# A change to a kernel

A Trainium2 kernel in raw Bass. Each change is traced through the code before it is run; then its result is given, and at the end why.

## The inputs

From the reference program:

~~~python
D_MODEL = 2048
BATCH = 1
SEQ = 256
DEPTH = 2
DEC_BATCH = 8
DEC_SEQ = 1
PAST_LEN = 2048
PAGE_SIZE = 128
N_A_LAYERS = DEPTH // 2
N_B_LAYERS = DEPTH - N_A_LAYERS
DN_HEAD_DIM = 128
DN_QK_HEADS = D_MODEL // 128
DN_V_HEADS = 2 * DN_QK_HEADS
DN_KEY_DIM = DN_QK_HEADS * DN_HEAD_DIM
DN_VAL_DIM = DN_V_HEADS * DN_HEAD_DIM
DN_CONV_DIM = 2 * DN_KEY_DIM + DN_VAL_DIM
DN_CONV_W = 4
DN_CHUNK = 64
DN_IN_DIM = DN_CONV_DIM + DN_VAL_DIM + 2 * DN_V_HEADS
SWA_HEAD_DIM = 64
SWA_HEADS = D_MODEL // SWA_HEAD_DIM
SWA_KV_HEADS = SWA_HEADS // 8
SWA_GROUP = SWA_HEADS // SWA_KV_HEADS
SWA_Q_DIM = SWA_HEADS * SWA_HEAD_DIM
SWA_KV_DIM = SWA_KV_HEADS * SWA_HEAD_DIM
WINDOW = 128
ATTN_SCALE = SWA_HEAD_DIM ** -0.5
REL_BUCKETS = 32
REL_MAX_DIST = 128
D_FF = -(-8 * D_MODEL // (3 * 256)) * 256
EPS = 1e-6
kernel_name = 'yoco_gated_deltanet_swa_sink_step'
_drawn_inputs = setup_inputs
def setup_inputs(seed: int = 0) -> dict:
    key = jax.random.key(seed)
    ks = jax.random.split(key, 24)
    def nrm(k, shape, scale):
        return jax.random.normal(k, shape, jnp.float32) * scale
    D = D_MODEL
    dt = jnp.exp(jax.random.uniform(ks[11], (N_A_LAYERS, DN_V_HEADS), jnp.float32,
                                    minval=math.log(1e-3), maxval=math.log(1e-1)))
    return {
        'x_prompt': nrm(ks[0], (BATCH, SEQ, D), 1.0),
        'x_sample': nrm(ks[1], (DEC_BATCH, DEC_SEQ, D), 1.0),
        'state_delta': nrm(ks[2], (N_A_LAYERS, DEC_BATCH, DN_V_HEADS, DN_HEAD_DIM, DN_HEAD_DIM), 0.05),
        'state_conv': nrm(ks[3], (N_A_LAYERS, DEC_BATCH, DN_CONV_W - 1, DN_CONV_DIM), 1.0),
        'cache_k_win': nrm(ks[4], (DEC_BATCH, WINDOW, SWA_KV_HEADS, SWA_HEAD_DIM), 1.0),
        'cache_v_win': nrm(ks[5], (DEC_BATCH, WINDOW, SWA_KV_HEADS, SWA_HEAD_DIM), 1.0),
        'norm_mix': 1.0 + nrm(ks[6], (DEPTH, D), 0.05),
        'norm_ffn': 1.0 + nrm(ks[7], (DEPTH, D), 0.05),
        'w_in_a': nrm(ks[8], (N_A_LAYERS, D, DN_IN_DIM), D ** -0.5),
        'conv_w_a': nrm(ks[9], (N_A_LAYERS, DN_CONV_W, DN_CONV_DIM), DN_CONV_W ** -0.5),
        'a_log': jnp.log(jax.random.uniform(ks[10], (N_A_LAYERS, DN_V_HEADS), jnp.float32, minval=1.0, maxval=16.0)),
        'dt_bias': dt + jnp.log(-jnp.expm1(-dt)),
        'gnorm_a': 1.0 + nrm(ks[12], (N_A_LAYERS, DN_HEAD_DIM), 0.05),
        'w_out_a': nrm(ks[13], (N_A_LAYERS, DN_VAL_DIM, D), DN_VAL_DIM ** -0.5),
        'norm_kv': 1.0 + nrm(ks[14], (D,), 0.05),
        'w_kv': nrm(ks[15], (D, 2 * SWA_KV_DIM), D ** -0.5),
        'w_q_b': nrm(ks[16], (N_B_LAYERS, D, SWA_Q_DIM), D ** -0.5),
        'w_o_b': nrm(ks[17], (N_B_LAYERS, SWA_Q_DIM, D), SWA_Q_DIM ** -0.5),
        'sinks': nrm(ks[18], (N_B_LAYERS, SWA_HEADS), 0.5),
        'rel_bias': nrm(ks[19], (REL_BUCKETS, SWA_HEADS), 0.5),
        'w_gate_up': nrm(ks[20], (DEPTH, D, 2 * D_FF), D ** -0.5),
        'w_down': nrm(ks[21], (DEPTH, D_FF, D), D_FF ** -0.5),
        'norm_final': 1.0 + nrm(ks[22], (D,), 0.05),
    }
def setup_inputs(seed=0):
    import zlib
    import numpy as np
    out = dict(_drawn_inputs(seed))
    spreads = {}
    factors = {'sinks': 6.522}
    for name, (base, spread) in spreads.items():
        noise = np.random.default_rng([zlib.crc32(name.encode()), seed]).standard_normal(out[name].shape)
        drawn = base * np.exp(spread * noise) if base else spread * noise
        out[name] = __import__('jax').numpy.asarray(drawn.astype(out[name].dtype))
    for name, factor in factors.items():
        out[name] = (out[name] * factor).astype(out[name].dtype)
    return out
~~~

## The kernel

This version passes the check below. Parts that the changes do not touch are left out, as marked.

~~~python
from contextlib import ExitStack
import concourse.bass as bass
import numpy as np
from concourse import mybir
ALU = mybir.AluOpType
ACT = mybir.ActivationFunctionType
AX = mybir.AxisListType
F32 = mybir.dt.float32
F32R = mybir.dt.float32r
ds = bass.ds
P = 128
HP = P // 2
QP = P // 4
EPS = 1e-6
CHUNK = 128
RAW = 4
ELEMS = 1024
# ... lines 18 to 36 stand in the diff
    c = np.concatenate([c, h], axis=1)
    dist = 2 * WINDOW - 1 - np.arange(3 * WINDOW)
    exact = BUCKETS // 2
    far = exact + (np.log(np.maximum(dist, exact).astype(np.float32) / exact)
                   / np.log(np.float32(WINDOW / exact)) * (BUCKETS - exact)).astype(np.int32)
    bucket = np.where(dist < exact, dist, np.minimum(far, BUCKETS - 1))
# ... lines 43 to 49 stand in the diff
              w_gate_up, w_down, norm_final, masks_in, buckets_in,
              y_prompt, y_sample, delta_p, conv_p, kwin_p, vwin_p, delta_s, conv_s, kwin_s, vwin_s):
    D = x_prompt.shape[2]
    NP = x_prompt.shape[1]
    NB = x_sample.shape[0]
    T = NP + NB
    KT = D // P
    VH = state_delta.shape[2]
# ... lines 58 to 63 left out
    HD = cache_k.shape[3]
# ... lines 65 to 96 left out
    with ctx:
        def sb(name, shape, dt=F32, stack=ctx):
            return stack.enter_context(nc.sbuf_tensor(name, shape, dt))
        def sem(name):
            return ctx.enter_context(nc.semaphore(name))
        lower = [ctx.enter_context(nc.psum_tensor(f"bank{i}", [P, 512], F32)) for i in range(4)]
        upper = ctx.enter_context(nc.psum_tensor("upper", [P, 4, 512], F32))
        bank = lower + [upper[:, i, :] for i in range(4)]
        B = bank[4:]
# ... lines 106 to 116 stand in the diff
        h_lo = sb("h_lo", [P, KT, T], F32R)
        w_raw = sb("w_raw", [P, RAW, ELEMS])
        w_hi = sb("w_hi", [P, SPL, ELEMS], F32R)
        w_lo = sb("w_lo", [P, SPL, ELEMS], F32R)
        rstd = sb("rstd", [P, T])
        norm_sq = sb("norm_sq", [P, 2, T])
        norm_h = sb("norm_h", [P, 2, T])
        dl = ExitStack()
        with dl:
# ... lines 126 to 133 left out
            tab_eb = sd("tab_eb", [P, VH, 3])
            gc_rows = sd("gc_rows", [VH, NP])
            setup = ExitStack()
            with setup:
# ... lines 138 to 140 left out
                ba = su("ba", [VH, 8, T])
# ... lines 142 to 144 left out
                gb_pad = su("gb_pad", [VH, 2, P])
# ... lines 146 to 158 left out
            with tail:
                def st_(name, shape, dt=F32):
                    return sb(name, shape, dt, tail)
# ... lines 162 to 165 left out
                qk = st_("qk", [P, 2, T])
# ... lines 167 to 174 left out
                Pa = st_("Pa", [P, 4, HP])
# ... lines 176 to 180 left out
                Tm = st_("Tm", [P, 4, HP])
                Xm = st_("Xm", [P, 4, HP])
# ... lines 183 to 186 left out
                S1 = st_("S1", [P, 2, P])
                S2 = st_("S2", [P, 2, P])
# ... lines 189 to 203 stand in the diff
                sc_b = st_("sc_b", [P, 4])
                sc_n = st_("sc_n", [P, 2])
                sc_e = st_("sc_e", [P, 4])
                sc_eg = st_("sc_eg", [P, 2, NB])
# ... lines 208 to 214 stand in the diff
            a_hi = sb("a_hi", [P, FT, T], F32R, low)
            a_lo = sb("a_lo", [P, FT, T], F32R, low)
            x_res = sb("x_res", [P, KT, T], F32, low)
            f_pair = sb("f_pair", [P, 4, T], F32, low)
            f_gate, f_h = f_pair[:, 0:2, :], f_pair[:, 2:4, :]
            f_sq = sb("f_sq", [P, 4, T], F32, low)
            part = sb("part", [P, 4, T], F32, low)
            k_t = sb("k_t", [P, NB, 2, P], F32, low)
# ... lines 223 to 284 left out
        ba_dve = sem("ba_dve")
        tables_done = sem("tables_done")
# ... lines 287 to 323 left out
        qn_ready = sem("qn_ready")
        v_turned = sem("v_turned")
# ... lines 326 to 332 stand in the diff
        et_pre = sem("et_pre")
        et_exp = sem("et_exp")
# ... lines 335 to 345 left out
        seq_dve = sem("seq_dve")
        qdec_ready = sem("qdec_ready")
        prompt_state_stored = sem("prompt_state_stored")
        dec_padded = sem("dec_padded")
        dec_pe = sem("dec_pe")
        dec_act = sem("dec_act")
        dec_dve = sem("dec_dve")
        s_loaded = sem("decode_state_landed")
        s_stored = sem("decode_state_stored")
        outer_pe = sem("outer_pe")
        outer_dve = sem("outer_dve")
# ... lines 357 to 416 left out
        def bc(ap, dim, n):
            shape = list(ap.shape)
            return ap.unsqueeze(dim).broadcast_to(shape[:dim] + [n] + shape[dim:])
# ... lines 420 to 431 left out
        def tiles(pe, c, tl, part=None, cut=6, ends=None, own=False):
# ... lines 433 to 493 left out
        def root_act(act, k, bk=0):
            if k:
                nc.scalar.preload_act_table_set("natural_log_exp_and_others")
            nc.scalar.activation(rstd[:, :], bank[bk][:, 0:T], ACT.Ln, bias=bias_c[:, 0:1],
                                 scale=1.0 / D).then_inc(norm_ln, 1)
# ... lines 499 to 1078 left out
        def _(sp):
# ... lines 1080 to 1180 left out
            def bias_rows_in(g):
                after(sp, p_add, 8 * (g - 1))
                rows = bias_tiles[4 * g:4 * g + 4, :, :]
                src = bass.AP(rows.tensor, rows.offset + WINDOW - 1,
                              [[3 * WINDOW - 1, P], [P * 3 * WINDOW, 4], [1, 2 * WINDOW]])
                sp.dma_start(bias[:, g % 2, :, :], src).then_inc(bias_in, 16)
# ... lines 1187 to 1206 left out
        def _(pool):
            pool.memset(bias_c[:, 0:1], EPS).then_inc(consts_set, 1)
            pool.memset(bias_c[:, 1:2], EPS * EPS * P).then_inc(consts_set, 1)
            pool.memset(gb_pad[:, :, :], 0.0).then_inc(consts_set, 1)
            pool.dma_start(buckets[:, :], buckets_in).then_inc(at_in, 16)
# ... lines 1212 to 1218 stand in the diff
            pool.wait_ge(at_brow, 1)
            pool.dma_start(bias_rows, brow[:, :]).then_inc(at_bst, 16)
            def cached_rows(g):
                after(pool, silu_done, 2 * g)
                after(pool, dec_padded, 5 * g)
                pool.tensor_copy(cacc[:, :, NP:T], prevconv[:, ds(g, 1), :, :]).then_inc(pool_prev, 1)
            def stage(G):
                after(pool, outer_dve, 16 * G)
                pool.tensor_copy(sc_n[:, :], tab_neg[:, ds(2 * G, 2)]).then_inc(staged, 1)
                pool.tensor_copy(sc_eg[:, :, :], row_eg[:, ds(2 * G, 2), :]).then_inc(staged, 1)
                pool.tensor_copy(sc_eb[:, :, :], tab_eb[:, ds(2 * G, 2), :]).then_inc(staged, 1)
# ... lines 1230 to 1238 left out
            def first_inverse(G):
                pool.wait_ge(inv_dve, 15 * G + 1)
                pool.tensor_tensor(Um[:, 0:2, :], bc(ident_h, 1, 2), PaT[:, 0:2, :], ALU.subtract).then_inc(um_ready, 1)
                for b in range(2):
                    at, to = slice(HP * b, HP * (b + 1)), slice(HP * (1 - b), HP * (2 - b))
                    pool.wait_ge(um_ready, 3 * G + (1 + b))
                    pool.tensor_tensor(Um[to, 2:4, :], bc(ident_h[at, :], 1, 2), PaT[at, 2:4, :], ALU.subtract
                                       ).then_inc(um_ready, 1)
# ... lines 1247 to 1265 stand in the diff
                pool.wait_ge(ba_act, 7)
                pool.dma_start(gc_dram, gc_rows[:, :]).then_inc(gc_out, 16)
                pool.wait_ge(gc_out, 16)
# ... lines 1269 to 1275 stand in the diff
            def turn(g, G):
                for j in range(12):
                    if G is not None:
                        if j == 0:
                            stage(G)
                        elif j == 1:
# ... lines 1282 to 1289 stand in the diff
                            stage_gate(g)
                        elif j == 10:
# ... lines 1292 to 1299 left out
        def _(act):
            act.dma_start(ident, masks_in[:, 0:P]).then_inc(ident_in, 16)
# ... lines 1302 to 1314 left out
            for t in range(KT):
                act.wait_ge(x_turned, t + 2)
                nc.scalar.activation(x_first[:, t, 0:NP], bank[t % 4][:, 0:NP], ACT.Copy).then_inc(x_copied, 1)
# ... lines 1318 to 1352 left out
            def write_gates(n):
# ... lines 1354 to 1367 left out
                elif n == 3:
# ... lines 1369 to 1374 left out
                    nc.scalar.activation(tab_neg[:, :], bank[7][:, VH:2 * VH], ACT.Exp).then_inc(ba_act, 1)
                else:
                    act.wait_ge(ba_pe, 4)
                    nc.scalar.activation(row_eg[:, :, :], bank[6][:, 0:VH * NB], ACT.Exp).then_inc(ba_act, 1)
                    at = VH * NB
                    nc.scalar.activation(tab_eb[:, :, 0], bank[6][:, at:at + VH], ACT.Exp).then_inc(ba_act, 1)
                    nc.scalar.activation(tab_eb[:, :, 1], bank[6][:, at + VH:at + 2 * VH], ACT.Copy).then_inc(ba_act, 1)
            def unit_copy(g, u, odd):
                first = isinstance(g, int) and g == 0 and u == 0
                act.wait_ge(w_used, 5 if first else 12 * g + (C_IN + 4 * (u + 1)))
# ... lines 1385 to 1406 left out
                for t in (2 * u, 2 * u + 1):
                    nc.scalar.activation(cacc[:, t, 0:NP], craw[:, t, 0:NP], ACT.Copy,
                                         scale=convw[:, ds(g, 1), t, 0]).then_inc(conv_tap, 1)
            def silu_qk(g, G):
                act.wait_ge(conv_out, 2 * g + 1)
                if G is not None:
# ... lines 1413 to 1419 stand in the diff
                after(act, qn_ready, g)
                nc.scalar.activation(k_sq[:, :], qk[:, 1, :], ACT.Square).then_inc(sq_ready, 1)
# ... lines 1422 to 1428 stand in the diff
                act.wait_ge(unit_copied, 3 * G + 3)
                nc.scalar.activation(zs[:, :, :], zs[:, :, :], ACT.Silu).then_inc(z_done, 1)
            def silu_v(g):
                act.wait_ge(conv_out, 2 * g + 2)
                nc.scalar.activation(vv, vv, ACT.Silu).then_inc(silu_done, 1)
                nc.scalar.preload_act_table_set("natural_log_exp_and_others")
            def early(g, n):
# ... lines 1436 to 1442 left out
                elif n == 22:
# ... lines 1444 to 1446 left out
                    nc.scalar.activation(k_sq[:, :], k_sq[:, :], ACT.Exp, scale=-0.5).then_inc(rn_ready, 1)
# ... lines 1448 to 1450 left out
            def step(G, n):
# ... lines 1452 to 1463 left out
                elif n == 5:
                    act.wait_ge(inv_pe, 12 * G + 2)
                    nc.scalar.activation(twos(Pa), pair23, ACT.Copy).then_inc(inv_act, 1)
# ... lines 1467 to 1471 left out
                elif n == 7:
                    act.wait_ge(inv_pe, 12 * G + 6)
                    nc.scalar.activation(twos(Um), pair23, ACT.Copy).then_inc(inv_act, 1)
                    for b in range(2):
                        at, to = slice(HP * b, HP * (b + 1)), slice(HP * (1 - b), HP * (2 - b))
                        m = nc.scalar.activation(Us[to, :, :], pair23[at, 1, :].rearrange("p (m n) -> p m n", m=2), ACT.Copy)
                    m.then_inc(inv_act, 1)
                elif n == 12:
                    act.wait_ge(inv_pe, 12 * G + 9)
                    for b in range(2):
                        at = slice(HP * b, HP * (b + 1))
                        m = nc.scalar.activation(UF[at, :, at], Um[at, :, :], ACT.Copy)
                    m.then_inc(inv_act, 1)
                elif n == 13:
                    act.wait_ge(inv_dve, 15 * G + 13)
                    nc.scalar.activation(Um[0:HP, 0:2, :], UF[HP:P, 0:2, HP:P], ACT.Copy).then_inc(inv_act, 1)
                    after(act, on_added, G)
                    nc.scalar.activation(q_sq[:, :], qk[:, 0, :], ACT.Square, scale=float(P * EPS ** 0.5)).then_inc(q_sq_ready, 1)
                elif n == 14:
                    act.wait_ge(inv_pe, 12 * G + 12)
                    for b in range(2):
                        m = nc.scalar.activation(UF[0:HP, 2 * b:2 * b + 2, HP:P],
                                                 B[0][HP * b:HP * (b + 1), 0:P].rearrange("p (m n) -> p m n", m=2),
# ... lines 1495 to 1511 stand in the diff
                    act.wait_ge(on_ss, G + 1)
                    for i in range(2):
                        nc.scalar.activation(sqn[:, i, :], B[i][:, 0:T], ACT.Ln, bias=bias_c[:, 1:2],
                                             scale=1.0 / P).then_inc(on_ln, 1)
                    act.wait_ge(on_ln, 2 * G + 2)
                    nc.scalar.activation(sqn[:, :, :], sqn[:, :, :], ACT.Exp, scale=-0.5).then_inc(on_rn, 1)
# ... lines 1518 to 1586 left out
        def _(pe):
# ... lines 1588 to 1621 left out
            def write_gates(n):
                if n == 0:
                    pe.wait_ge(ba_dve, 7)
                    pe.wait_ge(prev_copied, 3)
                    for q_, src in ((0, 6), (1, 1)):
                        for c in range(2):
                            at = (2 * q_ + c) * VH
                            m = nc.tensor.transpose(bank[4][:, at:at + VH], ba[:, src, c * P:(c + 1) * P], ident[0:VH, 0:VH])
                    m.then_inc(ba_pe, 1)
                elif n == 1:
# ... lines 1632 to 1637 left out
                    nc.tensor.matmul(bank[7][:, 0:2 * VH], incl, tok_gb[:, 0, :, :], start=True, stop=True).then_inc(ba_pe, 1)
                else:
                    pe.wait_ge(ba_dve, 10)
                    nc.tensor.matmul(bank[6][:, 0:VH * NB], ones[0:VH, :], dexp[:, :, :], start=True, stop=True)
                    for q_ in range(2):
                        at = VH * NB + q_ * VH
# ... lines 1644 to 1647 left out
            def quarter(b, half_):
                at = HP * b + QP * half_
                return slice(at, at + QP)
            def each4(out, lhsT, rhs_):
                for i in range(2):
                    for b in range(2):
                        for m_ in (i, i + 2):
                            to = block(b if m_ < 2 else 1 - b)
                            mm = nc.tensor.matmul(out[to, m_ // 2, i * HP:(i + 1) * HP], lhsT(m_, b), rhs_(m_, b),
                                                  start=True, stop=True)
                return mm
            def half(t):
# ... lines 1660 to 1670 stand in the diff
                    pe.wait_ge(qn_ready, G + 1)
                    after(pe, outer_dve, 16 * G - 4)
                    for c in range(2):
                        m = nc.tensor.matmul(B[2][:, c * 2 * P:(c + 1) * 2 * P], qk[:, 1, c * P:(c + 1) * P],
                                             qk[:, :, c * P:(c + 1) * P], start=True, stop=True)
# ... lines 1676 to 1678 left out
                    for h in range(2):
                        for c in range(2):
                            at = (2 * h + c) * P
# ... lines 1682 to 1690 left out
                elif n == 4:
# ... lines 1692 to 1694 left out
                    each4(pair01, half(PaT), half(Pa)).then_inc(inv_pe, 1)
# ... lines 1696 to 1703 left out
                elif n == 6:
                    inv(inv_act, 2)
                    inv(inv_dve, 5)
                    each4(pair23, half(PaT), half(Pa)).then_inc(inv_pe, 1)
# ... lines 1708 to 1722 left out
                elif n == 11:
                    inv(inv_dve, 11)
                    for m_ in range(4):
                        for b in range(2):
                            lo, up = quarter(b, 1), quarter(b, 0)
# ... lines 1728 to 1730 left out
                elif n == 12:
                    inv(inv_dve, 12)
                    for m_ in range(4):
                        for b in range(2):
                            lo, up = quarter(b, 1), quarter(b, 0)
# ... lines 1736 to 1738 left out
                elif n == 13:
                    inv(inv_act, 7)
                    inv(inv_dve, 14)
                    for i in range(2):
                        for b in range(2):
                            m_ = 2 * b + i
# ... lines 1745 to 1747 left out
                elif n == 14:
                    inv(inv_act, 8)
                    inv(inv_dve, 15)
                    for i in range(2):
                        for b in range(2):
                            known = UF[block(1), 2 + i, block(1)] if b else Um[block(0), i, :]
                            m = nc.tensor.matmul(B[0][block(b), i * HP:(i + 1) * HP], Xm[block(b), i, :], known,
                                                 start=True, stop=True)
                    m.then_inc(inv_pe, 1)
                elif n == 15:
                    inv(inv_act, 9)
                    for h in range(2):
                        m = nc.tensor.matmul(B[1][:, h * P:(h + 1) * P], UF[:, 2 * h, :], vtok[:, h, 0, :],
# ... lines 1761 to 1769 stand in the diff
                    for h in range(2):
                        m = nc.tensor.matmul(B[2][:, h * NP:h * NP + P], vn[:, h, :], intraT[:, 2 * h, :],
                                             start=True, stop=True)
                    m.then_inc(seq_pe, 1)
                    pe.wait_ge(seq_dve, 7 * G + 2)
                    pe.wait_ge(k_copied, G + 1)
                    nc.tensor.matmul(B[3][:, 0:2 * P], ktok[:, 0, :], vn2[:, :, :], start=True,
# ... lines 1777 to 1790 stand in the diff
                elif n == 18:
                    pe.wait_ge(seq_dve, 7 * G + 4)
                    for h in range(2):
# ... lines 1794 to 1801 stand in the diff
                    for h in range(2):
                        out = B[2][:, h * NP + P:(h + 1) * NP]
                        nc.tensor.matmul(out, S1[:, h, :], qdec[:, h, :], start=True, stop=False)
                        m = nc.tensor.matmul(out, vn[:, h, :], intraT[:, 2 * h + 1, :], start=False, stop=True)
                    m.then_inc(seq_pe, 1)
# ... lines 1807 to 1830 stand in the diff
                    for i in range(2):
                        m = nc.tensor.matmul(B[i][:, 0:T], ones, sqn[:, i, :], start=True, stop=True)
                    m.then_inc(on_ss, 1)
            def early(g, G):
                pe.wait_ge(sq_ready, 3 * g + 3)
# ... lines 1836 to 1843 stand in the diff
            def turn(g, G):
                for j in range(12):
# ... lines 1846 to 1899 left out
        def _(dve):
            tt, ts, stt = nc.vector.tensor_tensor, nc.vector.tensor_scalar, nc.vector.scalar_tensor_tensor
# ... lines 1902 to 1930 left out
            def conv_state(n):
# ... lines 1932 to 1935 left out
                else:
# ... lines 1937 to 1939 left out
                    nc.vector.tensor_reduce(prevconv[:, :, 2:4, :], pc[:, 2 * KT:CT, :, :].rearrange(
                        "p (g t) b r -> p g t b r", t=2), AX.X, ALU.add).then_inc(prev_dve, 2)
            def write_gates(n):
                if n == 0:
                    dve.wait_ge(ba_act, 1)
                    ts(ba[:, 3, :], ba[:, 0, :], 1.0, None, ALU.add).then_inc(ba_dve, 1)
                    dve.wait_ge(ba_dve, 1)
                    nc.vector.reciprocal(ba[:, 1, :], ba[:, 3, :]).then_inc(ba_dve, 1)
                    dve.wait_ge(ba_act, 3)
                    ts(ba[:, 2, :], ba[:, 2, :], hcol[:, 1:2], None, ALU.add).then_inc(ba_dve, 1)
                    dve.wait_ge(ba_dve, 3)
                    ts(ba[:, 7, :], ba[:, 2, :], 0.0, None, ALU.max).then_inc(ba_dve, 1)
                    dve.wait_ge(ba_dve, 4)
                    stt(ba[:, 4, :], ba[:, 7, :], -2.0, ba[:, 2, :], ALU.mult, ALU.add).then_inc(ba_dve, 1)
                elif n == 1:
                    dve.wait_ge(ba_act, 5)
                    tt(ba[:, 0, :], ba[:, 7, :], ba[:, 5, :], ALU.add).then_inc(ba_dve, 1)
                    dve.wait_ge(ba_dve, 6)
                    ts(ba[:, 6, :], ba[:, 0, :], hcol[:, 2:3], -1.0, ALU.mult, ALU.mult).then_inc(ba_dve, 1)
                    dve.wait_ge(ba_dve, 7)
                    eye = ident[0:VH, 0:VH].unsqueeze(2).broadcast_to([VH, VH, NB])
# ... lines 1961 to 1972 stand in the diff
                    dve.wait_ge(conv_tap, 4 * g + (2 * u + k - 1))
# ... lines 1974 to 1977 left out
                n = T if j == 3 else NP
                stt(cacc[:, t, 0:n], craw[:, t, j:j + n], convw[:, ds(g, 1), t, j], cacc[:, t, 0:n], ALU.mult, ALU.add
                    ).then_inc(conv_out if k == 7 else conv_step, 1)
            def early(g, n):
                if 10 <= n < 14:
                    m_ = n - 10
# ... lines 1984 to 1997 left out
                elif n == 19:
                    dve.wait_ge(sq_ready, 3 * g + 2)
                    tt(k_hl[:, 1, :], k_sq[:, :], k_hl[:, 0, :].bitcast(F32), ALU.subtract).then_inc(sq_ready, 1)
                elif n == 22:
                    dve.wait_ge(rn_ready, g + 1)
                    tt(qk[:, 1, :], qk[:, 1, :], k_sq[:, :], ALU.mult).then_inc(qn_ready, 1)
# ... lines 2004 to 2019 left out
            def step(G, n):
# ... lines 2021 to 2023 left out
                h2 = lambda ap: ap.rearrange("p (h n) -> p h n", h=2)
# ... lines 2025 to 2042 left out
                elif 4 <= n <= 13 and n != 9:
# ... lines 2044 to 2059 left out
                    elif n == 6:
                        got(4)
                        tt(a2(Pb[:, :, :]), b2(pair23), m22(ident_h), ALU.add).then_inc(inv_dve, 1)
# ... lines 2063 to 2068 left out
                    elif n == 10:
                        got(8)
                        tt(twos(Um), twos(Um), pair01, ALU.subtract).then_inc(inv_dve, 1)
# ... lines 2072 to 2076 left out
                    elif n == 12:
                        got(10)
                        dve.wait_ge(inv_act, 9 * G + 7)
                        for b in range(2):
                            at = HP * b
# ... lines 2082 to 2084 left out
                        nc.vector.transpose(Tm[QP:HP, :, 0:QP], UF[0:QP, :, QP:HP]).then_inc(inv_dve, 1)
# ... lines 2086 to 2089 left out
                elif n in (15, 18):
# ... lines 2091 to 2093 left out
                    col = lambda s: s[:, c::2].unsqueeze(2).broadcast_to([P, 2, P])
                    tt(vn[:, :, :], h2(B[1 - c][:, 0:2 * P]), col(sc_b), ALU.mult).then_inc(seq_dve, 1)
# ... lines 2096 to 2129 stand in the diff
                        m = stt(S2[:, h, :], S1[:, h, :], egR[:, h, P - 1:P], B[3][:, h * P:(h + 1) * P],
# ... lines 2131 to 2143 stand in the diff
                        dve.wait_ge(q_sq_ready, G + 1)
                        tt(sqn[:, :, :], sqn[:, :, :], bc(q_sq[:, :], 1, 2), ALU.add).then_inc(on_added, 1)
# ... lines 2146 to 2428 left out
    masks, buckets = shape_constants()
# ... lines 2430 to 2445 left out
~~~

## The check

Each version is built for the chip and then run in the instruction-level simulator with its race detector on. The run must end, and the outputs must be finite and agree with the reference within bounds. A version can fail by a data race, a semaphore race, a deadlock, NaN or inf, wrong values, a read of memory that it has not written, or a refusal by the build. The simulator fills memory that was never written with NaN and refuses most reads of bytes that still belong to an earlier tile. The race detector takes semaphore waits and drains, with what follows from them, as order. Queue order serves between TensorE's matmuls and transposes, except in the row-tile case below; on another engine it does not order a compute instruction's write after an earlier compute instruction's read, whatever the distance. It also counts as data races, when nothing orders them, two engines on one PSUM bank and 32-partition quadrant, reads included; two matmuls from different row tiles of one tiling mode into one bank and quadrant; and two Pool instructions in which different Q7 cores both read or both write the same 16 partitions, the cores being counted from each operand's start partition. A wait on an engine's compute instruction covers its earlier compute instructions. Most reads of SBUF or PSUM bytes last written under another tensor's name are refused, padding included.

## Change 1, to the kernel above

~~~diff
--- before.py
+++ after.py
@@ -18,19 +18,17 @@
 WINDOW = 128
 BUCKETS = 32
 MASKED = -1e30
-NCONST = 5
+NCONST = 4
 NHALF = 4
 SEL = 8
+NSEL = 2 * SEL + 8
 def shape_constants():
     i = np.arange(P)
     row, col = i[:, None], i[None, :]
     up = row < col
     same = lambda m: row // m == col // m
     level = lambda m: same(2 * m) & ~same(m) & up
-    tile, b = row // 32, row % 8
-    here = (b % 4 == tile) & (row % 32 < 16)
-    gather = here & np.where(row % 32 < 8, (col < 96) & (col % 32 == b), col == 96 + b)
-    blocks = [row == col, row <= col, up, row >= 0, gather]
+    blocks = [row == col, row <= col, up, row >= 0]
     c = np.concatenate([b.astype(np.float32) * np.ones((P, P), np.float32) for b in blocks], axis=1)
     halves = [row == col, up & same(16), level(16).T, level(32)]
     h = np.concatenate([np.concatenate([b[0:64, 0:64], b[64:P, 64:P]]).astype(np.float32) for b in halves], axis=1)
@@ -43,7 +41,14 @@
     valid = (dist >= 0) & (dist < WINDOW)
     onehot = ((bucket[None, :] == np.arange(BUCKETS)[:, None]) & valid).astype(np.float32)
     floor = np.where(valid, 0.0, MASKED).astype(np.float32)[None, :] * np.ones((BUCKETS, 1), np.float32)
-    c = np.concatenate([c, (row % 32 == np.arange(SEL)[None, :]).astype(np.float32)], axis=1)
+    y = row % 32
+    part, r = np.where(y < SEL, y // 2, -1), y % 2
+    token = row // 32 + 4 * r == np.arange(SEL)[None, :]
+    first = [np.where(r == k, (part == 0) * 1.0 - (part == 1) + (part == 2), 0.0) for k in range(2)]
+    rest = [1.0 * ((r == k) & (part == 1)) for k in range(2)]
+    c = np.concatenate([c, token & (part == 0), token & (part == 3), *first, *rest,
+                        1.0 * ((part == 0) | (part == 1)) - (part == 2), part == 2, part == 3, part != 3
+                        ], axis=1).astype(np.float32)
     return np.ascontiguousarray(c), np.ascontiguousarray(np.concatenate([onehot, floor], axis=1))
 def yoco_step(nc, x_prompt, x_sample, state_delta, state_conv, cache_k, cache_v, norm_mix, norm_ffn,
               w_in, conv_w, a_log, dt_bias, gnorm, w_out, norm_kv, w_kv, w_q, w_o, sinks, rel_bias,
@@ -106,11 +111,14 @@
         pair01, pair23 = upper[:, 0:2, 0:P], upper[:, 2:4, 0:P]
         def twos(t):
             return t[:, :, :].rearrange("p (a m) n -> p a (m n)", a=2)
-        masks = sb("masks", [P, NCONST * P + NHALF * HP + SEL])
-        ident, incl, strict, ones, gather = (masks[:, i * P:(i + 1) * P] for i in range(NCONST))
+        masks = sb("masks", [P, NCONST * P + NHALF * HP + NSEL])
+        ident, incl, strict, ones = (masks[:, i * P:(i + 1) * P] for i in range(NCONST))
         ident_h, base_h, lvl16_h, lvl32_h = (
             masks[:, NCONST * P + i * HP:NCONST * P + (i + 1) * HP] for i in range(NHALF))
-        sel8 = masks[:, NCONST * P + NHALF * HP:NCONST * P + NHALF * HP + NB]
+        sel = masks[:, NCONST * P + NHALF * HP:]
+        key_sel, query_sel = sel[:, 0:NB], sel[:, NB:2 * NB]
+        k_first, k_rest = ([sel[:, 2 * NB + 2 * i + r:2 * NB + 2 * i + r + 1] for r in range(2)] for i in range(2))
+        d_first, d_rest, is_query, not_query = (sel[:, 2 * NB + 4 + i:2 * NB + 5 + i] for i in range(4))
         gains = sb("gains", [P, 6 * KT + 1])
         bias_c = sb("bias_c", [P, 2])
         h_hi = sb("h_hi", [P, KT, T], F32R)
@@ -189,15 +197,14 @@
                 s_dec = st_("s_dec", [P, 2, NB, P])
                 strow = st_("strow", [4 * (3 + NB), P])
                 crow = st_("crow", [P, 4, 3 + NB])
-                kmask = st_("kmask", [96, NB, P], F32R)
-                dec_dr = st_("dec_dr", [96, 2, P], F32R)
-                kq_diag = st_("kq_diag", [P, NB * 33])
-                kq_rows = st_("kq_rows", [P, 2, P])
+                kmask = st_("kmask", [P, 2, P], F32R)
+                dec_dr = st_("dec_dr", [P, 2, P], F32R)
+                kq_diag = st_("kq_diag", [P, 2 * (P + 1)])
                 q_sq = st_("q_sq", [P, T])
                 ones_r = st_("ones_r", [P, P], F32R)
                 floor = st_("floor", [P, P])
                 k_hl = st_("k_hl", [P, 2, T], F32R)
-                kv_pad = st_("kv_pad", [P, 3, 96])
+                kv_pad = st_("kv_pad", [P, 3, P])
                 dec_qk = st_("dec_qk", [P, NB])
                 dec_sel = st_("dec_sel", [P, 2, NB])
                 sc_g = st_("sc_g", [P, 4])
@@ -208,7 +215,7 @@
                 sc_eb = st_("sc_eb", [P, 2, 3])
                 sqn, oT, rhs, UF, Fm = norm_sq, norm_h, vn, NT, Xm
                 vv = cacc[:, 2:4, :]
-                dec_kd = Pa[0:96, 0:2, :].rearrange("p a n -> p (a n)").bitcast(F32R)
+                dec_k = Pa[:, 0:2, :].rearrange("p a n -> p (a n)")
                 dec_d = Pb[:, :, :].rearrange("p (h a) n -> p h (a n)", h=2)
         low = ExitStack()
         with low:
@@ -326,7 +333,6 @@
         v_copied = sem("v_copied")
         k_turned = sem("k_turned")
         k_copied = sem("k_copied")
-        kmask_ready = sem("kmask_ready")
         gc_out = sem("gc_out")
         gc_landed = sem("gc_landed")
         gc_first = sem("gc_first")
@@ -1212,7 +1218,7 @@
             pool.dma_start(relb[:, :], rel_bias).then_inc(at_in, 16)
             pool.wait_ge(x_copied, KT + 1)
             pool.memset(craw[:, :, 0:3], 0.0).then_inc(pads_set, 1)
-            for t in (kq_diag[:, :], kv_pad[:, :, :], dec_qk[:, :]):
+            for t in (kq_diag[:, :], kv_pad[:, :, :]):
                 pool.memset(t, 0.0).then_inc(pads_set, 1)
             pool.wait_ge(norm_lo, KT // 2)
             pool.dma_start(x_spill, x_first[:, :, :].rearrange("p t n -> p (t n)")).then_inc(x_spilled, 16)
@@ -1247,19 +1253,19 @@
                 pool.wait_ge(um_ready, 3 * G + 3)
             def decode_pads(G):
                 pool.wait_ge(qn_ready, G + 1)
-                diag = kq_diag[:, :].rearrange("p (b c) -> p b c", c=33)
-                thrice = kv_pad[:, :, :].rearrange("p m (g c) -> p m g c", c=32)[:, :, :, 0:NB]
+                diag = kq_diag[:, :].rearrange("p (r x) -> p r x", r=2)[:, :, 0:P].rearrange("p r (c y) -> p r c y", c=4)
+                thrice = lambda m: kv_pad[:, m, :].rearrange("p (c y) -> p c y", c=4)[:, :, 0:6].rearrange(
+                    "p c (k r) -> p c k r", r=2)
+                rc = lambda t: t.rearrange("p (r c) -> p r c", r=2)
+                three = lambda t: t.rearrange("p (r c) -> p c r", r=2).unsqueeze(2).broadcast_to([P, 4, 3, 2])
                 k, q = qk[:, 1, NP:T], qk[:, 0, NP:T]
-                pool.tensor_tensor(diag[:, :, 0], k, ones[:, 0:NB], ALU.mult).then_inc(dec_padded, 1)
-                pool.tensor_copy(diag[:, :, NB], q).then_inc(dec_padded, 1)
-                pool.tensor_copy(thrice[:, 0, :, :], bc(k, 1, 3)).then_inc(dec_padded, 1)
+                pool.tensor_tensor(diag[:, :, :, 0:6:2], rc(k).unsqueeze(3).broadcast_to([P, 2, 4, 3]),
+                                   ones[:, 0:3 * NB].rearrange("p (r c k) -> p r c k", r=2, c=4), ALU.mult
+                                   ).then_inc(dec_padded, 1)
+                pool.tensor_copy(diag[:, :, :, 6], rc(q)).then_inc(dec_padded, 1)
+                pool.tensor_copy(thrice(0), three(k)).then_inc(dec_padded, 1)
                 for h in range(2):
-                    pool.tensor_copy(thrice[:, 1 + h, :, :], bc(vv[:, h, NP:T], 1, 3)).then_inc(dec_padded, 1)
-            def decode_keys(G):
-                pool.wait_ge(dec_dve, 11 * G + 2)
-                pool.tensor_tensor(kmask[:, :, :], bc(dec_kd.bitcast(F32), 1, NB),
-                                   sel8[0:96, :].unsqueeze(2).broadcast_to([96, NB, P]),
-                                   ALU.mult).then_inc(kmask_ready, 1)
+                    pool.tensor_copy(thrice(1 + h), three(vv[:, h, NP:T])).then_inc(dec_padded, 1)
             def first_turn():
                 pool.wait_ge(prev_dve, 4)
                 cached_rows(0)
@@ -1269,7 +1275,7 @@
                 pool.dma_start(gcb[:, :, :], gc_dram[0:2, :].unsqueeze(0).broadcast_to([P, 2, NP])).then_inc(gc_first, 16)
                 pool.wait_ge(x_spilled, 16)
                 pool.wait_ge(at_bst, 16)
-                pool.wait_ge(tables_done, 2)
+                pool.wait_ge(tables_done, 3)
                 stage_gate(0)
                 strict_beta(0)
                 pool.dma_start(conv_s[0, :, 0:2, :], state_conv[0, :, 1:3, :]).then_inc(stored, 16)
@@ -1282,8 +1288,6 @@
                             first_inverse(G)
                         elif j == 2:
                             decode_pads(G)
-                        elif j == 8:
-                            decode_keys(G)
                     if g is not None:
                         if j == 3:
                             cached_rows(g)
@@ -1413,7 +1417,7 @@
                     act.wait_ge(seq_pe, 7 * G + 4)
                     act.wait_ge(qdec_ready, G + 1)
                     act.wait_ge(dec_padded, 5 * G + 5)
-                    act.wait_ge(dec_pe, 4 * G + 1)
+                    act.wait_ge(dec_pe, 3 * G + 1)
                 nc.scalar.activation(qk[:, :, :], cacc[:, 0:2, :], ACT.Silu).then_inc(silu_done, 1)
             def square_qk(g):
                 act.wait_ge(silu_done, 2 * g + 1)
@@ -1422,7 +1426,7 @@
                 act.wait_ge(sq_ready, 3 * g + 1)
                 nc.scalar.activation(k_hl[:, 0, :], k_sq[:, :], ACT.Copy).then_inc(sq_ready, 1)
             def decode_out(G):
-                act.wait_ge(dec_pe, 4 * G + 4)
+                act.wait_ge(dec_pe, 3 * G + 3)
                 nc.scalar.activation(oT[:, :, NP:T], B[1][:, 0:2 * NB].rearrange("p (h b) -> p h b", h=2),
                                      ACT.Copy).then_inc(dec_act, 1)
             def silu_z(G):
@@ -1495,17 +1499,24 @@
                                                  ACT.Copy, scale=-1.0)
                     m.then_inc(inv_act, 1)
                 elif n == 16:
+                    act.wait_ge(dec_pe, 3 * G + 1)
+                    nc.scalar.activation(dec_k, B[0][:, 2 * P:3 * P], ACT.Copy).then_inc(dec_act, 1)
                     act.wait_ge(seq_pe, 7 * G + 3)
                     nc.scalar.activation(S1[:, :, :], B[3][:, 0:2 * P], ACT.Copy).then_inc(seq_act, 1)
+                elif n == 17:
+                    act.wait_ge(dec_act, 4 * G + 1)
+                    for r in range(2):
+                        m = nc.scalar.activation(kmask[:, r, :], dec_k, ACT.Copy, scale=k_first[r])
+                    m.then_inc(dec_act, 1)
                 elif n == 19:
-                    act.wait_ge(dec_dve, 11 * G + 7)
-                    nc.scalar.activation(dec_dr[:, :, :], dec_d[0:96, :, :], ACT.Copy).then_inc(dec_act, 1)
+                    act.wait_ge(dec_dve, 8 * G + 6)
+                    nc.scalar.activation(dec_dr[:, :, :], dec_d, ACT.Copy, scale=d_first).then_inc(dec_act, 1)
                     act.wait_ge(seq_pe, 7 * G + 6)
                     nc.scalar.activation(oT[:, :, 0:NP], B[2][:, :].rearrange("p (h n) -> p h n", h=2),
                                          ACT.Copy).then_inc(seq_act, 1)
                 elif n == 20:
                     act.wait_ge(seq_act, 2 * G + 2)
-                    act.wait_ge(dec_act, 2 * G + 2)
+                    act.wait_ge(dec_act, 4 * G + 4)
                     after(act, on_scaled, G)
                     nc.scalar.activation(sqn[:, :, :], oT[:, :, :], ACT.Square).then_inc(on_sq, 1)
                 elif n == 23:
@@ -1660,11 +1671,6 @@
                 return lambda m_, b: t[block(b), m_, :]
             def full(t):
                 return lambda m_, b: t[block(b), m_, block(b)]
-            def outer(i):
-                for bb in range(2):
-                    mm = nc.tensor.matmul(B[2 + i % 2][:, bb * 2 * P:(bb + 1) * 2 * P], kmask[:, 2 * i + bb, :],
-                                          dec_dr[:, :, :], start=True, stop=True)
-                return mm
             def step(G, n):
                 inv = lambda s, k: pe.wait_ge(s, (9 if s is inv_act else 15) * G + k)
                 if n == 1:
@@ -1761,9 +1767,9 @@
                                              start=True, stop=True)
                     m.then_inc(seq_pe, 1)
                     pe.wait_ge(dec_padded, 5 * G + 5)
-                    for i in range(3):
-                        nc.tensor.transpose(B[0][0:96, i * P:(i + 1) * P], kv_pad[:, i, :], ident)
-                    nc.tensor.matmul(B[0][0:96, 3 * P:3 * P + NB], kv_pad[:, 0, :], qk[:, 0, NP:T], start=True,
+                    for i, m_ in enumerate((1, 2, 0)):
+                        nc.tensor.transpose(B[0][:, i * P:(i + 1) * P], kv_pad[:, m_, :], ident)
+                    nc.tensor.matmul(B[0][:, 3 * P:3 * P + NB], kv_pad[:, 0, :], qk[:, 0, NP:T], start=True,
                                      stop=True).then_inc(dec_pe, 1)
                 elif n == 16:
                     pe.wait_ge(seq_dve, 7 * G + 1)
@@ -1777,14 +1783,15 @@
                                      stop=True).then_inc(seq_pe, 1)
                 elif n == 17:
                     pe.wait_ge(seq_act, 2 * G + 1)
-                    pe.wait_ge(dec_dve, 11 * G + 4)
+                    pe.wait_ge(dec_dve, 8 * G + 2)
+                    pe.wait_ge(dec_act, 4 * G + 1)
                     nc.tensor.matmul(B[0][:, 0:2 * P], qk[:, 1, P:2 * P], S1[:, :, :], start=True,
                                      stop=True).then_inc(seq_pe, 1)
                     pe.wait_ge(s_loaded, 32 * G + 32)
                     for r in range(2):
                         for c in range(4):
-                            b = 4 * r + c
-                            m = nc.tensor.matmul(B[1][32 * c:32 * c + 32, 0:2 * P], kq_diag[:, 32 * b:32 * b + 32],
+                            b, at = 4 * r + c, P * r + 32 * c
+                            m = nc.tensor.matmul(B[1][32 * c:32 * c + 32, 0:2 * P], kq_diag[:, at:at + 32],
                                                  s_dec[:, :, b, :], start=(r == 0), stop=(r == 1),
                                                  tile_position=(0, 32 * c))
                     m.then_inc(dec_pe, 1)
@@ -1794,8 +1801,6 @@
                         m = nc.tensor.matmul(B[0][:, h * P:(h + 1) * P], UF[:, 2 * h + 1, :], rhs[:, h, :],
                                              start=True, stop=True)
                     m.then_inc(seq_pe, 1)
-                    pe.wait_ge(dec_dve, 11 * G + 5)
-                    nc.tensor.matmul(B[1][:, 0:2 * P], gather, kq_rows[:, :, :], start=True, stop=True).then_inc(dec_pe, 1)
                 elif n == 19:
                     pe.wait_ge(seq_dve, 7 * G + 5)
                     pe.wait_ge(qdec_ready, G + 1)
@@ -1807,24 +1812,25 @@
                     pe.wait_ge(seq_dve, 7 * G + 6)
                     nc.tensor.matmul(B[3][:, 0:2 * P], ktok[:, 1, :], vn2[:, :, :], start=True,
                                      stop=True).then_inc(seq_pe, 1)
-                    pe.wait_ge(dec_dve, 11 * G + 10)
+                    pe.wait_ge(dec_dve, 8 * G + 6)
                     for h in range(2):
                         m = nc.tensor.matmul(B[1][:, h * NB:(h + 1) * NB], dec_d[:, h, :], dec_sel[:, h, :],
                                              start=True, stop=True)
                     m.then_inc(dec_pe, 1)
                 elif n == 21:
-                    pe.wait_ge(kmask_ready, G + 1)
-                    pe.wait_ge(dec_dve, 11 * G + 11)
+                    pe.wait_ge(dec_dve, 8 * G + 8)
                     pe.wait_ge(seq_act, 2 * G + 2)
-                    outer(0).then_inc(outer_pe, 1)
+                    pe.wait_ge(dec_act, 4 * G + 4)
                     pe.wait_ge(seq_dve, 7 * G + 7)
-                    outer(1).then_inc(outer_pe, 1)
-                elif n == 22:
-                    pe.wait_ge(outer_dve, 16 * G + 4)
-                    outer(2).then_inc(outer_pe, 1)
+                    for r in range(2):
+                        for c in range(4):
+                            at = slice(32 * c, 32 * c + 32)
+                            m = nc.tensor.matmul(B[c][:, r * 2 * P:(r + 1) * 2 * P], kmask[at, r, :], dec_dr[at, :, :],
+                                                 start=True, stop=True, tile_position=(32 * c, 0))
+                            if r:
+                                m.then_inc(outer_pe, 1)
                 elif n == 23:
                     pe.wait_ge(outer_dve, 16 * G + 8)
-                    outer(3).then_inc(outer_pe, 1)
                     pe.wait_ge(on_sq, G + 1)
                     pe.wait_ge(rn_ln, min(G + 1, GROUPS - 1) + 1)
                     pe.wait_ge(on_added, G + 1)
@@ -1836,8 +1842,7 @@
                 if G is None:
                     pe.wait_ge(aux_copied, 3)
                 if G is not None:
-                    pe.wait_ge(dec_act, 2 * G + 2)
-                    pe.wait_ge(seq_dve, 7 * G + 5)
+                    pe.wait_ge(outer_dve, 16 * G + 4)
                 nc.tensor.matmul(B[0][:, 0:T], ones_r[:, :], k_hl[:, 0, :], start=True, stop=False)
                 nc.tensor.matmul(B[0][:, 0:T], ones_r[:, :], k_hl[:, 1, :], start=False, stop=True
                                  ).then_inc(ss_ready, 1)
@@ -1961,12 +1966,15 @@
                     tt(dexp[:, :, :], bc(ba[:, 6, NP:T], 1, VH), eye, ALU.mult).then_inc(ba_dve, 1)
                     dve.wait_ge(consts_set, 3)
                     for q_, src in ((0, 6), (1, 1)):
-                        nc.vector.tensor_copy(gb_pad[:, q_, :].rearrange("p (g c) -> p g c", c=32)[:, :, 0:NB],
-                                              bc(ba[:, src, NP:T], 1, 4)).then_inc(ba_dve, 1)
+                        nc.vector.tensor_copy(gb_pad[:, q_, :].rearrange("p (c y) -> p c y", c=4)[:, :, 0:NB].rearrange(
+                            "p c (k r) -> p c k r", r=2), ba[:, src, NP:T].rearrange("p (r c) -> p c r", r=2).unsqueeze(
+                            2).broadcast_to([VH, 4, 4, 2])).then_inc(ba_dve, 1)
                 else:
                     dve.wait_ge(ba_act, 13)
                     ts(tab_neg[:, :], tab_neg[:, :], -1.0, None, ALU.mult).then_inc(tables_done, 1)
                     stt(tab_eb[:, :, 2], tab_eb[:, :, 0], -1.0, tab_eb[:, :, 1], ALU.mult, ALU.mult).then_inc(tables_done, 1)
+                    dve.wait_ge(tables_done, 2)
+                    ts(tab_eb[:, :, 2], tab_eb[:, :, 2], not_query, is_query, ALU.mult, ALU.add).then_inc(tables_done, 1)
             def conv(g, u, k):
                 j, t = k // 2, 2 * u + k % 2
                 if j == 1:
@@ -2096,34 +2104,33 @@
                     dve.wait_ge(seq_dve, 7 * G + k)
                     tt(vn2[:, :, :], vn[:, :, :], col(sc_e), ALU.mult).then_inc(seq_dve, 1)
                     if n == 18:
-                        dve.wait_ge(dec_pe, 4 * G + 3)
-                        dve.wait_ge(dec_dve, 11 * G + 4)
-                        for h in range(2):
-                            stt(dec_d[0:96, h, :], B[1][0:96, h * P:(h + 1) * P], sc_eb[0:96, h, 2:3], dec_d[0:96, h, :],
-                                ALU.mult, ALU.add).then_inc(dec_dve, 1)
-                        nc.vector.tensor_copy(dec_d[96:P, :, :], h2(B[1][96:P, 0:2 * P])).then_inc(dec_dve, 1)
-                        for h in range(2):
-                            stt(dec_sel[:, h, :], ident[:, 96:96 + NB], sc_eb[:, h, 0:1], dec_qk[:, :], ALU.mult,
-                                ALU.add).then_inc(dec_dve, 1)
+                        dve.wait_ge(dec_act, 4 * G + 2)
+                        for r in range(2):
+                            m = stt(kmask[:, r, :], dec_k, k_rest[r], kmask[:, r, :].bitcast(F32),
+                                    ALU.mult, ALU.add)
+                        m.then_inc(dec_dve, 1)
                 elif n == 16:
-                    dve.wait_ge(dec_pe, 4 * G + 1)
-                    nc.vector.tensor_copy(dec_kd, B[0][0:96, 0:P]).then_inc(dec_dve, 1)
-                    dve.wait_ge(dec_dve, 11 * G + 1)
-                    tt(dec_kd[64:96], B[0][64:96, 0:P], dec_kd[64:96].bitcast(F32), ALU.subtract).then_inc(dec_dve, 1)
-                    tt(dec_d[0:96, :, :], h2(B[0][0:96, P:3 * P]), sc_eb[0:96, :, 1].unsqueeze(2).broadcast_to([96, 2, P]),
+                    dve.wait_ge(dec_pe, 3 * G + 1)
+                    tt(dec_d, h2(B[0][:, 0:2 * P]), sc_eb[:, :, 1].unsqueeze(2).broadcast_to([P, 2, P]),
                        ALU.mult).then_inc(dec_dve, 1)
-                    tt(dec_qk[0:96, :], B[0][0:96, 3 * P:3 * P + NB], ident[0:96, 0:NB], ALU.mult).then_inc(dec_dve, 1)
+                    tt(dec_qk[:, :], B[0][:, 3 * P:3 * P + NB], key_sel, ALU.mult).then_inc(dec_dve, 1)
                 elif n == 17:
                     dve.wait_ge(seq_pe, 7 * G + 4)
                     for h in range(2):
                         stt(rhs[:, h, :], B[0][:, h * P:(h + 1) * P], sc_n[:, h:h + 1], vtok[:, h, 1, :],
                             ALU.mult, ALU.add).then_inc(seq_dve, 1)
-                    dve.wait_ge(dec_pe, 4 * G + 2)
-                    nc.vector.tensor_copy(kq_rows[:, :, :], h2(B[1][:, 0:2 * P])).then_inc(dec_dve, 1)
+                    dve.wait_ge(dec_dve, 8 * G + 2)
+                    for h in range(2):
+                        stt(dec_sel[:, h, :], query_sel, sc_eb[:, h, 0:1], dec_qk[:, :], ALU.mult, ALU.add
+                            ).then_inc(dec_dve, 1)
+                    dve.wait_ge(dec_pe, 3 * G + 2)
+                    for h in range(2):
+                        stt(dec_d[:, h, :], B[1][:, h * P:(h + 1) * P], sc_eb[:, h, 2:3], dec_d[:, h, :],
+                            ALU.mult, ALU.add).then_inc(dec_dve, 1)
                 elif n == 19:
-                    dve.wait_ge(dec_act, 2 * G + 1)
-                    mid = dec_dr[32:64]
-                    tt(mid, dec_d[32:64, :, :], mid.bitcast(F32), ALU.subtract).then_inc(dec_dve, 1)
+                    dve.wait_ge(dec_act, 4 * G + 3)
+                    stt(dec_dr[:, :, :], dec_d, d_rest, dec_dr[:, :, :].bitcast(F32), ALU.mult, ALU.add
+                        ).then_inc(dec_dve, 1)
                     dve.wait_ge(seq_pe, 7 * G + 7)
                     after(dve, prompt_state_stored, 16 * G)
                     for h in range(2):
@@ -2131,13 +2138,12 @@
                                 ALU.mult, ALU.add)
                     m.then_inc(seq_dve, 1)
                 elif n in (21, 22, 23):
-                    for i in ((0, 1), (2,), (3,))[n - 21]:
-                        dve.wait_ge(outer_pe, 4 * G + (i + 1))
-                        for bb in range(2):
+                    for c in ((0, 1), (2,), (3,))[n - 21]:
+                        dve.wait_ge(outer_pe, 4 * G + (c + 1))
+                        for r in range(2):
                             for h in range(2):
-                                s = s_dec[:, h, 2 * i + bb, :]
-                                at = (2 * bb + h) * P
-                                stt(s, s, sc_eg[:, h, 2 * i + bb:2 * i + bb + 1], B[2 + i % 2][:, at:at + P],
+                                b, at = 4 * r + c, (2 * r + h) * P
+                                stt(s_dec[:, h, b, :], s_dec[:, h, b, :], sc_eg[:, h, b:b + 1], B[c][:, at:at + P],
                                     ALU.mult, ALU.add).then_inc(outer_dve, 1)
                     if n == 21:
                         dve.wait_ge(on_sq, G + 1)
~~~

### Trace

1. Hunks in order.
- Constants: NCONST 5→4, `gather` removed, NSEL = 24 selector columns.
- `masks` resized; `key_sel`, `query_sel`, `k_first`, `k_rest`, `d_first`, `d_rest`, `is_query`, `not_query` added.
- `kmask` and `dec_dr` become [128,2,128] F32R, `kq_diag` [128,258], `kv_pad` [128,3,128]; `kq_rows` removed.
- `dec_k` is an F32 view of Pa[:,0:2].
- `kmask_ready`, the `dec_qk` memset and `decode_keys` removed; `decode_pads` re-laid; Pool waits `tables_done` 3.
- ACT: `dec_pe` 3 per group, `dec_act` 4 per group; new copies at n=16 (reads B[0]) and n=17; scaled copy at 19.
- PE: `outer` and the gather matmul removed; n=15 layout of B[0]; n=17 waits; n=21 row-tiled matmuls into B[0..3]; `early` wait.
- DVE: `gb_pad` layout, third `tables_done`, `dec_dve` 8 per group, n=21..23 read B[c].

2. Shapes. The host concatenates 8+8+2+2+4 = 24 columns; the device slices end at 2·8+4+3+1 = 24. `diag` is 258 split as 2×129, cut to 128, so element (r,c,y) sits at 129r+32c+y. PE reads `at = 128r+32c`, so round r sees each entry shifted by r: keys at rows 0,2,4 (+r), query at 6+r. The largest read ends at 128+96+32 = 256 ≤ 258. For r=0, c=3 the window 96:128 stops short of 129. This matches `part = y//2`, `r = y%2`.

3. Counts per group. `dec_pe`: n=15, 17, 19 give 3. `dec_act`: n=16 (1), 17 (2), 19 (3), `decode_out` (4). `dec_dve`: n=16 (1,2), 17 (3,4 for `dec_sel`; 5,6 for `dec_d`), 18 (7), 19 (8). `dec_padded` stays 5. `outer_pe` fires under `if r:` four times; `outer_dve` 4×4 = 16. For G=0, G=7 and G=15 the waits `8G+8`, `4G+4`, `3G+3` are 8/4/3, 64/32/24, 128/64/48, each the group's total. `tables_done` reaches 3.

4. The dropped memset: does a wait on `pads_set` lose an increment? The total falls from 4 to 3. The waiting lines are left out. As for the bytes, `tt(dec_qk[:, :], ...)` now writes all 128 partitions before `dec_sel` reads it behind `dve.wait_ge(dec_dve, 8 * G + 2)`.

5. The new ACT read of B[0] at n=16. PE n=15 writes B[0] columns 0:128 and 128:256 (values), 256:384 (keys), 384:392 (key·query), all on 128 partitions, then `dec_pe` becomes 3G+1. Two engines wait on that same value:
- ACT: `act.wait_ge(dec_pe, 3 * G + 1)` then `activation(dec_k, B[0][:, 2 * P:3 * P], ACT.Copy)`.
- DVE: `dve.wait_ge(dec_pe, 3 * G + 1)` then `tt(dec_d, h2(B[0][:, 0:2 * P]), ...)` and `tt(dec_qk, B[0][:, 3 * P:3 * P + NB], ...)`.

All three reads are in `upper[:,0]`, quadrants 0 to 3. Before the change DVE alone read this bank here. The Trainium skill, PSUM — Partial Sum Buffer, states that a ScalarE read and a VectorE read on one bank and quadrant collide even at disjoint columns, and the check counts this as a race.

6. Is ACT's read ordered after DVE's two? It needs a chain from `dec_dve` 8G+2 or from a later DVE instruction. ACT's earlier waits in the group's printed step lines are on `inv_pe`, `inv_dve` (at most 15G+13 printed), `on_added`, and `dec_pe` 3G+1. PE n=15 waits `inv_act` 9 and `dec_padded`, both before DVE n=16, which itself waits for PE n=15. The wait `seq_pe >= 7G+3` stands after the copy, and it rests on `seq_dve` 7G+2 from DVE n=15 anyway. The steps are also interleaved with `early`, `silu` and `unit_copy` calls whose placement is left out; the printed n=16 block holds no such wait.

7. Is DVE's read ordered after ACT's? It needs `dec_act >= 4G+1`, or a wait on a later ACT instruction, before DVE n=16. DVE's first `dec_act` wait of the group is `4 * G + 2` at n=18. PE n=17 waits both `dec_dve` 8G+2 and `dec_act` 4G+1, which holds its overwrite of B[0] behind both readers but does not order the readers with each other. For G=0, `dec_pe` reaches 1 and releases both engines. The same pattern recurs at G=7 (22) and G=15 (46). The printed code leaves two engines on bank B[0] unordered: a data race at the first group.

8. `dec_k` after the copy. ACT n=17 waits `dec_act` 4G+1 before reading it. DVE n=18 waits 4G+2 before reading `dec_k` and `kmask`. Pa's last PE readers precede n=15 on PE, and the `dec_pe` wait covers them. The next group's ACT write of Pa at n=5 waits `inv_pe`, after PE n=21 waited `dec_dve` 8G+8. Ordered.

9. `kmask` and `dec_dr` overwrite. ACT n=17 of group G+1 follows `dec_pe` 3(G+1)+1, a PE instruction later than n=21 of G, so the earlier matmul reads are covered. `dec_d` is read by ACT n=19 after `dec_dve` 8G+6, and DVE n=19 updates `dec_dr` after `dec_act` 4G+3.

10. B[1]. PE n=17 writes it; its earlier reader `vn` (DVE n=15, `B[1 - c]` with c=0) is covered through `seq_dve` 7G+1 at PE n=16. DVE n=17 reads it after `dec_pe` 3G+2; PE n=19 overwrites after `dec_dve` 8G+6. ACT `decode_out` reads after 3G+3, and PE n=21 waits `dec_act` 4G+4.

11. PE n=21, row tiles. Row tile c writes bank B[c] only, in both rounds, so no two row tiles share a bank. Prior readers: B[0] (DVE n=18) and B[3] (DVE n=19) by `seq_dve` 7G+7, B[2] by `seq_act` 2G+2. Both columns ranges use start=True without accumulation. `lhsT` and `rhs` start at partition 32c, matching `tile_position=(32 * c, 0)`.

12. After n=21. `early` waits `outer_dve` 16G+4, the four reads of B[0]; n=23 waits 16G+8 before writing B[0] and B[1]. The next group's n=1 waits 16(G+1)−4 = 16G+12 for B[2], which is c=2. The wait guarding B[3] (c=3, up to 16G+16) is in left-out lines. Whether `early` is placed after n=21 on PE is also left out; a placement before it would hang, but later than step 7's point.

13. Operands. `scale=k_first[r]` and `d_first` are [128,1] SBUF pointers on ACT. The `ts` on `tab_eb` takes two fp32 pointer scalars. Each DVE op has at most one PSUM input, and the SBUF inputs start at partition 0. Pool touches only SBUF; its five `decode_pads` instructions use all 128 partitions. SBUF use shrinks overall (`kmask` 4 KiB to 1 KiB). Whether the builder accepts the F32R row-tiled matmul, the Trainium skill does not say.

14. Weighing. The ACT copy of `B[0][:, 2P:3P]` and DVE's two reads of B[0] at n=16 share bank and quadrants, with a common release and no chain between them, at G=0 on every schedule. The open items (`pads_set` count, B[3] guard, `early` placement) rest on unseen lines and, like build acceptance, rank below it. The forecast is a data race from the PSUM bank conflict on B[0].

Verdict before the run: it fails with a data race (chance of passing: 8 in 100).

### Result

The version failed with a data race.

~~~text
PsumBankConflict: PSUM bank conflict (core 0): DVE READ(upper) and the earlier Activation READ(upper) both use PSUM bank 4, partitions 0-31, and nothing orders them: the earlier instruction is Activation instruction #127 and engine DVE is only synchronized with Activation instructions through #125.
Prior Instruction I-3779 : ACT Activation wait:S[dec_pe]>=1 out=[dt.float32@Pa_set:[[256, 128], [1, 128]]] in=[dt.float32@upper_set+256:[[2048, 128], [1, 128]], 0, 1, 0] func=ActivationFunctionType.Copy  update:S[dec_act]++1
Current Instruction I-25457 : DVE TensorTensor wait:S[dec_pe]>=1 out=[dt.float32@Pb_set:[[256, 128], [1, 256]]] in=[dt.float32@upper_set:[[2048, 128], [1, 256]], dt.float32@sc_eb_set+1:[[6, 128], [3, 2], [0, 128]]] op=AluOpType.mult  update:S[dec_dve]++1
~~~

## Trying a fix

Steps 5 to 7 found this fault. Activation #127 is the `dec_k` copy and the DVE TensorTensor is the `dec_d` multiply. Both wait for `dec_pe` >= 1 and read PSUM bank 4, `B[0]`, while DVE is synchronized only through Activation #125.

~~~diff
--- before.py
+++ after.py
@@ -2112,4 +2112,5 @@
                 elif n == 16:
                     dve.wait_ge(dec_pe, 3 * G + 1)
+                    dve.wait_ge(dec_act, 4 * G + 1)
                     tt(dec_d, h2(B[0][:, 0:2 * P]), sc_eb[:, :, 1].unsqueeze(2).broadcast_to([P, 2, P]),
                        ALU.mult).then_inc(dec_dve, 1)
~~~

The added wait puts both DVE reads of `B[0]`, for `dec_d` and `dec_qk`, behind the `dec_k` copy in every group. The next `dec_act` increment comes at ACT n=17, after a wait for the counted one, and no total changes. ACT needs nothing from DVE n=16 before its copy in the printed lines. Left-out interleaving could still deadlock, and the first race may hide a later race or a wrong value in the new row-tiled layout. Chance of passing: 80 in 100.

The patched version passed the check.

The patched version passed, which bears out that one wait on `dec_act` orders both VectorE reads in every group and that the left-out interleaving does not deadlock on it; it was not run on a chip. The patch cures the fault and keeps the ScalarE copy. It gives up the overlap of that copy with the `dec_d` and `dec_qk` reads. The printed code shows no second place to mend.

## Why change 1 failed

The rule comes from the Trainium skill, PSUM — Partial Sum Buffer: two engines must not use one bank and quadrant at once, reads and disjoint columns included. On a chip such an overlap raises a collision error and readers mostly get wrong data, so the harm is real (not run). Before the change VectorE made all the reads of `B[0]` in this step, so no second reader of the bank had to be ordered against it.

The trace in hindsight. Steps 5 to 7 decided it, and they hold. Step 6 rested partly on the left-out placement of `early`, `silu` and `unit_copy`; the failing run settled that nothing there orders the two reads. Step 8 rested its "Ordered" on ACT n=5 as the next group's write of `Pa`, but PE n=4 already reads `half(Pa)` before that, so an earlier write of `Pa` in that group stands in left-out lines. Steps 4 and 12 left the `pads_set` count, the `B[3]` guard and the placement of `early` open, and step 13 the acceptance of the matmuls by the build. The failing run reached the simulator, so the build accepted the F32R row-tiled matmuls. The patch touches none of the other points, and the patched version passed the check, so none of them is a fault that the check finds.

To carry over. When a PSUM access is moved to or added on a second engine, list every access by another engine to the same bank and quadrant, whatever wait releases it, and require that each such pair is ordered one way or the other by waits or drains; disjoint columns and read-only access give no protection.
